# A change to a kernel

A Trainium2 kernel in raw Bass. Each change is traced through the code before it is run; then its result is given, and at the end why.

## The inputs

From the reference program:

~~~python
D_MODEL = 1024
BATCH = 1
SEQ = 256
DEPTH = 1
EPS = 1e-6
NEG_INF = -1e30
FORCE_BONUS = 1e4
NSA_HEADS = 8
NSA_KV_GROUPS = 2
NSA_HPG = NSA_HEADS // NSA_KV_GROUPS
NSA_HEAD_DIM = 64
CMP_BLOCK = 32
CMP_STRIDE = 16
CMP_HIDDEN = 128
SEL_BLOCK = 64
SEL_TOPK = 16
N_LOCAL_FORCED = 2
WINDOW = 512
SEL_Q_CHUNK = 64
Q_BLOCK = 128
MLA_HEADS = 8
MLA_Q_LORA = 256
MLA_KV_LORA = 128
MLA_NOPE_DIM = 64
MLA_ROPE_DIM = 32
MLA_V_DIM = 64
ROPE_THETA = 10000.0
PEER_HEADS = 8
PEER_N_KEYS = 128
PEER_N_EXPERTS = PEER_N_KEYS * PEER_N_KEYS
PEER_QUERY_DIM = 256
PEER_TOPK = 16
PEER_TOKEN_CHUNK = 256
NSA_Q_W = NSA_HEADS * NSA_HEAD_DIM
NSA_KV_W = NSA_KV_GROUPS * NSA_HEAD_DIM
NSA_GATE_W = 3 * NSA_HEADS
MLA_OUT_W = MLA_HEADS * MLA_V_DIM
IN_SPLITS = (NSA_Q_W, NSA_KV_W, NSA_KV_W, NSA_KV_W, NSA_KV_W, NSA_KV_W, NSA_KV_W, NSA_GATE_W,
             MLA_Q_LORA, MLA_KV_LORA, MLA_ROPE_DIM, D_MODEL, D_MODEL)
IN_WIDTH = sum(IN_SPLITS)
~~~

The reference program's inputs, by name, type and shape:

~~~text
x: float32 [1, 256, 1024]
positions: int32 [1, 256]
norm1_g: float32 [1, 1024]
w_in: float32 [1, 1024, 3768]
nsa_cmp_pos_k: float32 [1, 32, 64]
nsa_cmp_w1_k: float32 [1, 2048, 128]
nsa_cmp_w2_k: float32 [1, 128, 64]
nsa_cmp_pos_v: float32 [1, 32, 64]
nsa_cmp_w1_v: float32 [1, 2048, 128]
nsa_cmp_w2_v: float32 [1, 128, 64]
mla_q_norm_g: float32 [1, 256]
mla_kv_norm_g: float32 [1, 128]
mla_w_uq: float32 [1, 256, 768]
mla_w_ukv: float32 [1, 128, 1024]
w_branch_nsa: float32 [1, 512, 1024]
w_branch_mla: float32 [1, 512, 1024]
w_out: float32 [1, 1024, 1024]
norm2_g: float32 [1, 1024]
peer_w_query: float32 [1, 1024, 2048]
peer_sub_keys_1: float32 [1, 128, 128]
peer_sub_keys_2: float32 [1, 128, 128]
peer_expert_down: float32 [1, 16384, 1024]
peer_expert_up: float32 [1, 16384, 1024]
norm_f_g: float32 [1024]
~~~

## The kernel

This version passes the check below. Parts that the changes do not touch are left out, as marked.

~~~python
from contextlib import ExitStack
import numpy as np
import concourse.bass as bass
from concourse import mybir
F32 = mybir.dt.float32
U32 = mybir.dt.uint32
I32 = mybir.dt.int32
ALU = mybir.AluOpType
ACT = mybir.ActivationFunctionType
AXX = mybir.AxisListType.X
P = 128
DM = 1024
TOK = 256
NT = TOK // P
KC = DM // P
HD = 64
# ... lines 17 to 24 left out
LOWEST = -3e38
# ... lines 26 to 39 left out
MLA_W = 416
# ... lines 41 to 44 left out
        self.eng, self.sem, self.n, self.turn = eng, sem, 0, 0
# ... lines 46 to 54 left out
def bc(ap, dims):
    return bass.AP(ap.tensor, ap.offset, [list(ap.ap[0])] + [list(d) for d in dims])
# ... lines 57 to 65 left out
def block_program(nc, a, out):
    ctx = ExitStack()
    with ctx:
        def sb(name, words, dt=F32):
            return ctx.enter_context(nc.sbuf_tensor(name, [P, words], dt))
        def sem(name):
            return ctx.enter_context(nc.semaphore(name))
        region_q = sb("region_q", 16384)
        region_w = sb("region_w", 16384)
        x_sb = sb("x_sb", 2048)
        gates = sb("gates", 4096)
        xT = sb("xT", 2048)
        oT = sb("oT", 2048)
        dn_spare = sb("dn_spare", 1024)
        pool_bd = sb("pool_bd", 6400)
        ident = sb("ident", 128)
        skT = sb("skT", 256)
        g1c = sb("g1c", 8)
        g2c = sb("g2c", 8)
        gmc = sb("gmc", 3)
        stat = sb("stat", 64)
        io16 = sb("io16", 16)
        o_mla1 = sb("o_mla1", 512)
        banks = [ctx.enter_context(nc.psum_tensor(f"bank{i}", [P, 512], F32)) for i in range(4)]
        xn_ps = ctx.enter_context(nc.psum_tensor("xn_ps", [P, DM], F32))
        banks += [xn_ps[:, 0:512], xn_ps[:, 512:DM]]
        banks += [ctx.enter_context(nc.psum_tensor(f"bank{i}", [P, 512], F32)) for i in (6, 7)]
        def view(t, at, *dims):
            n = int(np.prod(dims))
            v = t[:, at:at + n]
            if len(dims) == 2:
                return v.rearrange("p (a b) -> p a b", a=dims[0])
            if len(dims) == 3:
                return v.rearrange("p (a b c) -> p a b c", a=dims[0], b=dims[1])
            return v
        xs = view(x_sb, 0, 2, 1024)
        gt = view(gates, 0, 2, 2048)
        xTv = view(xT, 0, 8, 256)
        gfb = view(xT, 0, 1024)
        oTv = view(oT, 0, 8, 256)
        win = [view(region_q, 4096 * b, 4096) for b in range(2)]
        xsum1, xsum2 = view(dn_spare, 0, 4, P), view(dn_spare, 512, 4, P)
        wsum1, wsum2 = view(x_sb, 0, 4, 256), view(x_sb, 1024, 4, 256)
        def chunk(c):
            return win[c % 2][:, 0:8 * CHUNKS[c][1]].rearrange("p (k n) -> p k n", k=KC)
        at = [8192]
        def in_q(*dims):
            v = view(region_q, at[0], *dims)
# ... lines 114 to 117 left out
        S_sb = [in_q(2, 256) for _ in range(2)]
        P_sb = [in_q(2, 256) for _ in range(2)]
        PT_sb = [in_q(512) for _ in range(2)]
        o_nsa = [in_q(512) for _ in range(2)]
        o_tmp = in_q(512)
        sk_in = o_tmp[:, 0:256]
        Sc = o_tmp[:, 256:512]
        assert at[0] <= 16384
        wq = view(region_q, 0, KC, 2048)
        wbn = view(region_w, 0, 4, 1024)
        wbm = view(region_w, 4096, 4, 1024)
        wo = view(region_w, 8192, KC, 1024)
        at[0] = 4096
        def in_w(*dims):
            v = view(region_w, at[0], *dims)
            at[0] += int(np.prod(dims))
            return v
        w_uqn = in_w(2, NH, HD)
        mlaT = in_w(3, 256)
        rope = in_w(2, 12, 32)
        w_uk = in_w(NH, HD)
        w_uq, w_ukv = view(region_w, 0, 2, NH * QKW), view(region_w, 2 * NH * QKW, NH, 2 * HD)
        w1 = [in_w(16, P) for _ in range(2)]
        kvc = [in_w(256) for _ in range(2)]
        kk = [[in_w(256) for _ in range(2)] for _ in range(2)]
        blk = [in_w(16, 32) for _ in range(2)]
        assert at[0] <= 14336
        km = view(region_w, 14336, 8, 256).rearrange("p (j e) n -> p j e n", e=2)
        at[0] = 2 * NH * QKW + NH * 2 * HD
        mla_tok = in_w(2, MLA_W)
        ropt = [in_w(12, 16) for _ in range(2)]
        trig = in_w(2, 2, 16)
        ang = in_w(5, 32)
# ... lines 151 to 157 stand in the diff
        at[0] = 0
        def in_b(*dims):
            v = view(pool_bd, at[0], *dims)
            at[0] += int(np.prod(dims))
            return v
        qT = in_b(4, 256)
        keyT = [in_b(256) for _ in range(2)]
        val = [in_b(2, P) for _ in range(2)]
# ... lines 166 to 169 left out
        nsag = sb("nsag", 48)
        kcT = sb("kcT", 32)
        biasC = sb("biasC", 256)
        maskC = sb("maskC", 32)
        blkmask = sb("blkmask", 8)
        PTc = sb("PTc", 256)
        coef = sb("coef", 64)
        sums = sb("sums", 56)
        mxs = sb("mxs", 8)
# ... lines 179 to 191 left out
        soft, cof = (in_b(STEPS * TOP) for _ in range(2))
# ... lines 193 to 197 left out
        top_i = sb("top_i", 32, U32)
        pos_i = sb("pos_i", 16, U32)
        ab_i = sb("ab_i", 32, U32)
        chosen = sb("chosen", STEPS * TOP, U32)
        pos_i32 = sb("pos_i32", 2, I32)
        x_in = [sem(f"x_in{t}") for t in range(2)]
        win_in = [sem(f"win_in{b}") for b in range(2)]
        win_q_in = sem("win_q_in")
        win0_in = [sem(f"win0_in{k}") for k in range(KC)]
        win1_in = [sem(f"win1_in{h}") for h in range(2)]
        g1_in = sem("g1_in")
        vec_in, mla_w_in, mla_w_packed, cmp_w_in, g2_in, sk_sem, pos_in = (sem(n) for n in (
            "vec_in", "mla_w_in", "mla_w_packed", "cmp_w_in", "g2_in", "sk_sem", "pos_in"))
        wbn_in, wbm_in, wo_in, wq_in, gf_in = (sem(n) for n in ("wbn_in", "wbm_in", "wo_in", "wq_in", "gf_in"))
        wq01_in = sem("wq01_in")
        kk_in, wo_late_in = sem("kk_in"), sem("wo_late_in")
        clear = sem("clear")
        id_ready, mask_ready, const_ready = sem("id_ready"), sem("mask_ready"), sem("const_ready")
# ... lines 216 to 222 stand in the diff
        mt_mm, mt_cp = sem("mt_mm"), sem("mt_cp")
        g_mm, g_act, g_dve, gate_ready = sem("g_mm"), sem("g_act"), sem("g_dve"), sem("gate_ready")
        xsum_ready, wsum_ready = sem("xsum_ready"), sem("wsum_ready")
        x_back = [sem(f"x_back{t}") for t in range(2)]
        j_mm = sem("j_mm")
# ... lines 228 to 232 left out
        hid_mm, hid_u, hid_t, hid_ready = sem("hid_mm"), sem("hid_u"), sem("hid_t"), sem("hid_ready")
# ... lines 234 to 254 left out
        own_dve, own_act, own_pool = sem("own_dve"), sem("own_act"), sem("own_pool")
        UNITS = [(kind, t, j) for kind in ("sel", "win", "mla") for t in range(2) for j in range(4)]
        def heads(kind, j):
            return (2 * j, 2 * j + 1) if kind == "mla" else (j, 4 + j)
        HALVES = (slice(0, HD), slice(HD, P))
# ... lines 260 to 265 left out
        def x_part(t, kh):
            return xTv[:, 4 * kh:4 * kh + 4, t * P:(t + 1) * P]
        def w_part(c, kh, nh):
            return chunk(4 + c)[:, 4 * kh:4 * kh + 4, 256 * nh:256 * nh + 256]
        def gate_part(c, t, nh):
            return gt[:, t, 512 * c + 256 * nh:512 * c + 256 * nh + 256]
# ... lines 272 to 275 left out
        def xt_bank(t, half):
            return ((2, 3), (0, 1))[t][half]
# ... lines 278 to 290 left out
            return table[:, bass.ds(s * TOP + k, 1)]
        def expert_bank(s, half):
            return 2 * tile_of(s) + half
        w_in = a["w_in"]
        tok_rows = [slice(t * P, (t + 1) * P) for t in range(2)]
# ... lines 296 to 301 stand in the diff
        RSTD, GELU_C2, GELU_S1, HALF = 18, 36, 38, 40
        def per_token(what, t):
            return stat[:, what + t:what + t + 1]
        cols = [slice(half * 512, (half + 1) * 512) for half in range(2)]
        def up_row(n, at=slice(0, DM)):
            low, slot, _ = up_place(n)
# ... lines 308 to 313 left out
        def _(sp):
            def load_chunk(c):
                c0, n = CHUNKS[c]
                if c == 0:
                    for k in range(KC):
                        sp.dma_start(chunk(0)[:, k, :], w_in[k * P:(k + 1) * P, c0:c0 + n]).then_inc(win0_in[k], 16)
                    return
                if c == 1:
                    for half in range(2):
                        sp.dma_start(chunk(1)[:, :, 256 * half:256 * (half + 1)],
# ... lines 324 to 329 left out
                if c != 3:
                    sp.dma_start(chunk(c), w_in[:, c0:c0 + n].rearrange("(k p) n -> p k n", p=P)).then_inc(win_in[c % 2], 16)
                    return
                pairs = chunk(c).rearrange("p k (j g c) -> p k j g c", j=4, g=2)
                for g in range(2):
                    for k in range(KC):
                        sp.dma_start(pairs[:, k, :, g, :], w_in[k * P:(k + 1) * P, 256 * g:256 * (g + 1)].rearrange(
                            "p (j c) -> p j c", j=4)).then_inc(win_q_in, 16)
            for t in range(2):
                sp.dma_start(xs[:, t, :], a["x"][tok_rows[t], :]).then_inc(x_in[t], 16)
            load_chunk(0)
            load_chunk(1)
            sp.wait_ge(win0_in[KC - 1], 16)
# ... lines 343 to 347 left out
            for c in range(2):
                sp.dma_start(w2kd[:, c * HD:(c + 1) * HD], a["w2k"]).then_inc(cmp_w_in, 16)
            sp.dma_start(w2v, a["w2v"]).then_inc(cmp_w_in, 16)
            for v in range(2):
                sp.wait_ge(a_cp, 3 + v)
                for g in range(2):
                    rows = slice(g * HD, (g + 1) * HD)
                    sp.dma_start(kk[v][g][0:HD, :], kvc[v][rows, :]).then_inc(kk_in, 16)
                    sp.dma_start(kk[v][g][HD:P, 0:TOK - 1], kvc[v][rows, 1:TOK]).then_inc(kk_in, 16)
# ... lines 357 to 374 left out
            for t in range(2):
                sp.dma_start(xs[:, t, :], a["x"][tok_rows[t], :]).then_inc(x_back[t], 16)
# ... lines 377 to 381 left out
            sp.dma_start(gfb, a["norm_f_g"].rearrange("(o n) -> o n", o=1).broadcast_to([P, DM])).then_inc(gf_in, 16)
            sp.wait_ge(out_ready, 1)
            sp.dma_start(out[tok_rows[0], :], xs[:, 0, :]).then_inc(out_sem, 16)
            for half in range(2):
                sp.wait_ge((out_ready, out_act)[half], (2, 1)[half])
                sp.dma_start(out[tok_rows[1], cols[half]], out1(half)).then_inc(out_sem, 16)
            sp.wait_ge(out_sem, 48)
        @block.gpsimd
        def _(pool):
            own = Steps(pool, own_pool)
            pool.dma_start(g1c[:, :], a["norm1_g"].rearrange("o (k p) -> p (o k)", p=P), allow_slow_non_contiguous=True).then_inc(g1_in, 16)
            pool.dma_start(g2c[:, :], a["norm2_g"].rearrange("o (k p) -> p (o k)", p=P), allow_slow_non_contiguous=True).then_inc(g2_in, 16)
            own.link(pool.memset(ident[:, :], 0.0))
            pool.affine_select(out=ident[:, :], in_=ident[:, :], compare_op=ALU.not_equal, fill=1.0, base=0,
                               pattern=[[-1, P]], channel_multiplier=1).then_inc(id_ready, 1)
            def rstd(dst, src, n):
                own.link(pool.tensor_scalar(out=dst, in0=src, scalar1=1.0 / n, scalar2=EPS, op0=ALU.mult, op1=ALU.add))
                return pool.tensor_tensor(out=dst, in0=dst, in1=stat[:, 63:64], op=ALU.pow)
            own.link(pool.memset(stat[:, 63:64], -0.5))
            for t in range(2):
                pool.wait_ge(ssq[t], 2)
                both = stat[:, 2 + t:3 + t]
                own.link(pool.tensor_scalar(out=both, in0=stat[:, t:t + 1], scalar1=stat[:, 12 + t:13 + t], scalar2=EPS, op0=ALU.add, op1=ALU.add))
                pool.tensor_tensor(out=both, in0=both, in1=stat[:, 63:64], op=ALU.pow).then_inc(rstd1, 1)
# ... lines 406 to 421 left out
            for h in range(NH - 1, -1, -1):
# ... lines 423 to 427 left out
                if h == 3:
                    for t in range(2):
                        for part, width in enumerate((256, 128)):
                            pool.wait_ge(ssq_mla, 2 * t + part + 1)
                            rstd(stat[:, 8 + 2 * t + part:9 + 2 * t + part], stat[:, 4 + 2 * t + part:5 + 2 * t + part], width).then_inc(rstd_mla, 1)
# ... lines 433 to 454 left out
                    last = pool.tensor_tensor(out=out_[:, k, :], in0=in0[:, k, :], in1=in1[:, k, :], op=op)
                return last
            pool.wait_ge(xt_cp, 4)
            add(xsum1, x_part(1, 0), x_part(1, 1)).then_inc(xsum_ready, 1)
            pool.wait_ge(xsum_ready, 1)
# ... lines 460 to 467 stand in the diff
                    pool.wait_ge(g_mm, PARTS * c - 2)
                add(wsum1, w_part(c, 0, 1), w_part(c, 0, 0), ALU.subtract).then_inc(wsum_ready, 1)
                pool.wait_ge(wsum_ready, 4 * c + 1)
                add(wsum2, w_part(c, 1, 1), wsum1, ALU.subtract).then_inc(wsum_ready, 1)
                add(w_part(c, 0, 1), w_part(c, 1, 1), w_part(c, 0, 1), ALU.subtract).then_inc(wsum_ready, 1)
# ... lines 473 to 479 left out
            def rstd_h(t):
                pool.wait_ge(ssq2, 2 * t + 2)
                own.link(pool.tensor_tensor(out=stat[:, 16 + t:17 + t], in0=stat[:, 32 + 2 * t:33 + 2 * t],
                                            in1=stat[:, 33 + 2 * t:34 + 2 * t], op=ALU.add))
                of_h = per_token(RSTD, t)
                own.link(rstd(of_h, stat[:, 16 + t:17 + t], DM))
# ... lines 486 to 533 left out
            for n in range(RING, STEPS * SLOTS):
                if n == SLOTS:
                    rstd_h(1)
                if n == 10 * SLOTS:
                    pool.wait_ge(ssq3, 1)
                    rstd(stat[:, 26:27], stat[:, 24:25], DM).then_inc(rstd3, 1)
                up(n)
                for _ in range(2):
# ... lines 542 to 545 left out
            own.link(pool.tensor_tensor(out=stat[:, 27:28], in0=stat[:, 28:29], in1=stat[:, 29:30], op=ALU.add))
            pool.tensor_tensor(out=stat[:, 27:28], in0=stat[:, 27:28], in1=stat[:, 63:64], op=ALU.pow).then_inc(rstd3, 1)
        @block.scalar
        def _(act):
            own = Steps(act, own_act)
            def copy(out_, in_, scale=1.0):
                return act.activation(out_, in_, ACT.Copy, scale=scale)
            for t in range(2):
# ... lines 554 to 577 stand in the diff
                               accum_out=stat[:, 4 + 2 * t:5 + 2 * t]).then_inc(ssq_mla, 1)
                act.activation(rope[:, t, 8:12, :], mla_tok[:, t, 256:384].rearrange("p (a b) -> p a b", a=4), ACT.Square,
                               accum_out=stat[:, 5 + 2 * t:6 + 2 * t]).then_inc(ssq_mla, 1)
            a_unit(2, kvc[0]).then_inc(a_cp, 1)
            a_unit(3, kvc[1]).then_inc(a_cp, 1)
            a_unit(4, keyT[0]).then_inc(a_cp, 1)
            for t in range(2):
                a_unit(5 + t, val[0][:, t, :]).then_inc(a_cp, 1)
            a_unit(7, keyT[1]).then_inc(a_cp, 1)
            for t in range(2):
                a_unit(8 + t, val[1][:, t, :], P)
                act.activation(nsag[:, t * 24:(t + 1) * 24], banks[6 + (8 + t) % 2][:, P:P + 24], ACT.Tanh, scale=0.5).then_inc(a_cp, 1)
# ... lines 590 to 596 stand in the diff
                for e, rows in enumerate(HALVES):
                    last = copy(dst[rows, 2 * n:2 * n + 2, e, :], pairs[rows], scale)
                last.then_inc(j_act, 1)
            act.wait_ge(clear, 1)
            for b in range(2):
# ... lines 602 to 606 left out
            for j in range(4):
                a_unit(10 + j, qT[:, j, :], scale=HD ** -0.5).then_inc(a_cp, 1)
            for t, b in enumerate((1, 4)):
                act.wait_ge(pe_mm, t + 1)
                src = banks[b][:, 0:384].rearrange("p (a b) -> p a b", a=3)
                for quad in range(4):
                    rows, e = slice(32 * quad, 32 * (quad + 1)), 1 - quad // 2
                    copy(qm[rows, quad % 2::2, e, tok_rows[t]], src[rows, 0:2, :], mla_scale)
                    last = copy(km[rows, quad % 2::2, e, tok_rows[t]], bc(src[rows, 2, 0:1], [[0, 2], [1, P]]))
                last.then_inc(pe_cp, 1)
            def gate_copy(c):
                act.wait_ge(g_mm, PARTS * c + 1)
                copy(gate_part(c, 1, 1), product(PARTS * c)).then_inc(g_act, 1)
            def gate_tanh(c):
                for t in (1, 0):
                    act.wait_ge(g_dve, 6 * c + 6 - t)
                    block_ = gt[:, t, 512 * c:512 * (c + 1)]
                    act.activation(block_, block_, ACT.Tanh, scale=0.5).then_inc(gate_ready, 1)
            gate_copy(0)
            act.wait_ge(hid_u, 1)
            act.activation(cmpw[:, 2, :], cmpw[:, 1, :], ACT.Tanh, scale=GELU_S).then_inc(hid_t, 1)
            act.wait_ge(kc_mm, 2)
            act.wait_ge(const_ready, 1)
            copy(kcT[0:HD, 0:16], banks[2][0:HD, 0:16])
            copy(kcT[HD:P, 16:32], banks[2][HD:P, 16:32]).then_inc(kc_cp, 1)
# ... lines 632 to 637 left out
            for n, (kind, t, j) in enumerate(UNITS):
# ... lines 639 to 641 left out
                for e, h in enumerate(heads(kind, j)):
                    act.wait_ge(s_max, 2 * n + e + 1)
                    at_sum = (n // 4) * 8 + h
                    act.activation(P_sb[n % 2][:, e, 0:K], S_sb[n % 2][:, e, 0:K], ACT.Exp,
                                   bias=mxs[:, 2 * (n % 2) + e:2 * (n % 2) + e + 1], scale=-1.0,
# ... lines 647 to 656 left out
            for b in range(4):
                act.wait_ge(ot_mm, b + 1)
                t, part = b % 2, b // 2
                copy(oTv[:, 4 * part:4 * part + 4, tok_rows[t]], banks[b][:, :].rearrange("p (a b) -> p a b", a=4)).then_inc(ot_cp, 1)
            def mergedT_copy(t):
                for half in range(2):
                    act.wait_ge(mg_mm, 2 * t + half + 1)
                    copy(xTv[:, 4 * half:4 * half + 4, tok_rows[t]],
                         banks[mg_bank(t, half)][:, :].rearrange("p (a b) -> p a b", a=4), 0.5).then_inc(mg_cp, 1)
            def square_h(t):
                for half in range(2):
                    act.wait_ge(h_ready, 2 * t + half + 1)
                    at_sum = 32 + 2 * t + half
                    act.activation(mla_gate(t, half), xs[:, t, cols[half]], ACT.Square, accum_out=stat[:, at_sum:at_sum + 1]).then_inc(ssq2, 1)
            def scaledT_copy(t):
                act.wait_ge(g2_in, 16)
                for half in range(2):
                    act.wait_ge(xt2_mm, 2 * t + half + 1)
                    for k in range(4):
                        last = copy(oTv[:, 4 * half + k, tok_rows[t]], banks[xt2_bank(t, half)][:, k * P:(k + 1) * P],
                                    g2c[:, 4 * half + k:4 * half + k + 1])
                    last.then_inc(xt2_cp, 1)
            def back_copy():
                for half in range(2):
                    act.wait_ge(back_mm, half + 1)
                    own.mark(copy(xn1[:, cols[half]], banks[xt2_bank(1, half)][:, :]))
            def fill_xn1():
                own.wait()
                act.wait_ge(dn_used, NH * SLOTS)
                for half in range(2):
                    copy(xn_ps[:, cols[half]], xn1[:, cols[half]]).then_inc(xn_in, 1)
            def first_query_copy():
                act.wait_ge(q_mm, 1)
                copy(q_T[:, 0:P], first_qT[0]).then_inc(qt_cp, 1)
            def query_copy(p):
                act.wait_ge(q_mm, p + 2)
                copy(q_tok, banks[6][:, 0:256]).then_inc(q_cp, 1)
            def queryT_copy(p):
                act.wait_ge(qt_mm, p)
                copy(q_T, banks[6][:, 256:512]).then_inc(qt_cp, 1)
            def softmax_exp(p):
                act.wait_ge(top_ready, p + 1)
                act.activation(of_step(soft, p), ts_v, ACT.Exp, bias=d_stat[:, 0:1], scale=per_token(RSTD, tile_of(p)),
                               accum_out=d_stat[:, 1:2]).then_inc(exp_ready, 1)
            def gelu_tanh(s):
                act.wait_ge(poly_ready, s + 1)
                act.activation(gel[:, 1, :], gel[:, 0, :], ACT.Tanh, scale=per_token(GELU_S1, tile_of(s))).then_inc(tanh_ready, 1)
            def diagonal(k, s):
# ... lines 705 to 708 left out
                act.activation(diag[:, k, :], ident[:, :], ACT.Copy, scale=of_slot(cof, s, k)).then_inc(diag_ready, 1)
# ... lines 710 to 720 left out
            for s in range(LAST):
# ... lines 722 to 730 left out
                if s == NH + 1:
                    act.wait_ge(hy_ready, 1)
                    act.activation(gt[:, 1, 0:DM], xs[:, 0, :], ACT.Square, accum_out=stat[:, 24:25]).then_inc(ssq3, 1)
# ... lines 734 to 746 left out
            act.activation(gt[:, 1, cols[0]], banks[expert_bank(LAST, 0)][:, :], ACT.Square, scale=float(DM ** -0.5),
                           accum_out=stat[:, 28:29]).then_inc(ssq3, 1)
            act.wait_ge(hg_ready, 1)
            act.wait_ge(rstd3, 2)
            copy(out1(1), out1(1), stat[:, 27:28]).then_inc(out_act, 1)
        @block.vector
# ... lines 753 to 785 stand in the diff
                dve.tensor_scalar(out=ang[:, 4, 16 * t:16 * t + 16], in0=ang[:, 0, 0:16], scalar1=stat[:, 30 + t:31 + t],
                                  scalar2=None, op0=ALU.mult).then_inc(own_dve, 1)
            own.n += 2
            dve.wait_ge(own_dve, own.n)
            two_pi = 2.0 * np.pi
# ... lines 791 to 804 left out
            for e in range(2):
                for k in range(2):
                    dve.tensor_copy(w_uqn[:, k, :, :].rearrange("p (j e) c -> p j e c", e=2)[:, :, 1 - e, :],
                                    w_uq[:, k, :].rearrange("p (j e c) -> p j e c", e=2, c=QKW)[:, :, e, 0:HD]).then_inc(mla_w_packed, 1)
                dve.tensor_copy(w_uk.rearrange("p (j e) c -> p j e c", e=2)[:, :, 1 - e, :],
                                w_ukv.rearrange("p (j e) c -> p j e c", e=2)[:, :, e, 0:HD]).then_inc(mla_w_packed, 1)
            dve.wait_ge(vec_in, 32)
            for t in range(2):
                dve.wait_ge(mt_mm, t + 1)
# ... lines 814 to 819 stand in the diff
                    dve.tensor_tensor(out=blk[v][:, :, 16 * g:16 * g + 15],
                                      in0=bc(kk[v][g][:, 0:1], [[2, 16], [16, 15]]),
                                      in1=bc(pos_row[:, v, 0:1], [[1, 16], [0, 15]]), op=ALU.add).then_inc(blk_ready, 1)
            dve.wait_ge(trig_ready, 1)
            dve.wait_ge(j_mm, 3)
            dve.wait_ge(ssq_mla, 4)
            for t in range(2):
                src = bc(mla_tok[:, t, 384:385], [[0, 4], [1, ROPE]])
# ... lines 828 to 834 left out
                cos = bc(trig[:, 0, t, 0:1], [[0, 12], [1, 16]])
                sin = bc(trig[:, 1, t, 0:1], [[0, 12], [1, 16]])
# ... lines 837 to 850 left out
            def gate_sum(q):
# ... lines 852 to 859 left out
                if i == 4:
                    at_ = 512 * c + 256
                    other = bass.AP(gates, at_, [[4096, P], [2048 - 256, 2], [1, 256]])
                    dve.tensor_tensor(out=gt[:, :, at_:at_ + 256], in0=bc(product(q), [[0, 2], [1, 256]]), in1=other, op=ALU.add).then_inc(g_dve, 1)
# ... lines 864 to 869 left out
            link(dve.tensor_copy(cmpw[:, 0, :], banks[5][:, 0:64]))
            link(dve.tensor_tensor(out=cmpw[:, 1, :], in0=cmpw[:, 0, :], in1=cmpw[:, 0, :], op=ALU.mult))
            link(dve.tensor_scalar(out=cmpw[:, 1, :], in0=cmpw[:, 1, :], scalar1=GELU_C, scalar2=1.0, op0=ALU.mult, op1=ALU.add))
            dve.tensor_tensor(out=cmpw[:, 1, :], in0=cmpw[:, 1, :], in1=cmpw[:, 0, :], op=ALU.mult).then_inc(hid_u, 1)
            gate_sum(3)
            dve.wait_ge(hid_t, 1)
            link(dve.scalar_tensor_tensor(out=cmpw[:, 3, :], in0=cmpw[:, 2, :], scalar=1.0, in1=cmpw[:, 0, :], op0=ALU.add, op1=ALU.mult))
            link(dve.tensor_scalar(out=cmpw[:, 4, :], in0=cmpw[:, 3, :], scalar1=0.5, scalar2=None, op0=ALU.mult))
            dve.tensor_copy(hvrep.rearrange("p (g j n) -> p g j n", g=2, j=4),
                            bc(cmpw[:, 4, 32:33], [[16, 2], [0, 4], [1, 16]])).then_inc(hid_ready, 1)
            gate_sum(4)
            dve.wait_ge(kc_cp, 1)
            dve.tensor_tensor(out=VBD.rearrange("p (h d) -> p h d", h=NH), in0=bc(banks[2][:, 64:65], [[0, NH], [1, HD]]),
                              in1=bc(blkmask[:, 0:1], [[1, NH], [0, HD]]), op=ALU.mult).then_inc(vbd_ready, 1)
            dve.wait_ge(a_cp, 10)
            link(dve.tensor_scalar(out=nsag[:, :], in0=nsag[:, :], scalar1=0.5, scalar2=0.5, op0=ALU.mult, op1=ALU.add))
            gate_sum(5)
            def heads_scaled(dst, src, scal):
                return dve.tensor_tensor(out=dst.rearrange("p (h d) -> p h d", h=NH), in0=src.rearrange("p (h d) -> p h d", h=NH),
                                         in1=bc(scal, [[1, NH], [0, HD]]), op=ALU.mult)
            for t in range(2):
# ... lines 891 to 895 left out
                dve.tensor_tensor(out=sc3, in0=sc3, in1=bc(coef[:, 32:33], [[1, NH], [0, 16]]), op=ALU.subtract).then_inc(sc_max, 1)
# ... lines 897 to 916 left out
            def combine(gi):
                kind, t, _ = UNITS[4 * gi]
# ... lines 919 to 931 left out
            for n in range(N + 3):
# ... lines 933 to 939 left out
                if n < N:
# ... lines 941 to 945 left out
                    for e, h in enumerate(heads(kind, j)):
                        bias = maskM[:, t * P:t * P + K] if kind == "mla" else biasN[:, h, t * P:t * P + K]
                        m = 2 * (n % 2) + e
                        dve.tensor_tensor_reduce(out=S_sb[n % 2][:, e, 0:K], in0=banks[e][:, 0:K], in1=bias,
                                                 scale=-1.0, scalar=-LOWEST, op0=ALU.add, op1=ALU.min, accum_out=mxs[:, m:m + 1]).then_inc(s_max, 1)
# ... lines 951 to 971 left out
            def scaledT_copy(half):
                dve.wait_ge(xt2_mm, half + 1)
                dve.tensor_tensor(out=oTv[:, 4 * half:4 * half + 4, tok_rows[0]],
                                  in0=banks[xt2_bank(0, half)][:, :].rearrange("p (a b) -> p a b", a=4),
                                  in1=bc(g2c[:, 4 * half:4 * half + 1], [[1, 4], [0, P]]), op=ALU.mult).then_inc(xt2_cp, 1)
# ... lines 977 to 1169 left out
            for s in range(2):
                for k in range(SLOTS):
# ... lines 1172 to 1194 left out
                    if s == 0 and k == SLOTS - 1:
                        for _ in picking:
# ... lines 1197 to 1253 left out
            dve.tensor_tensor_reduce(out=gt[:, 1, cols[1]], in0=xs[:, 1, cols[1]], in1=xs[:, 1, cols[1]], scale=1.0 / DM, scalar=EPS,
                                     op0=ALU.mult, op1=ALU.add, accum_out=stat[:, 29:30]).then_inc(ssq3, 1)
            dve.tensor_tensor(out=out1(1), in0=xs[:, 1, cols[1]], in1=gfb[:, cols[1]], op=ALU.mult).then_inc(hg_ready, 1)
# ... lines 1257 to 1259 left out
            dve.tensor_scalar(out=out1(0), in0=out1(0), scalar1=stat[:, 27:28], scalar2=None,
                              op0=ALU.mult).then_inc(out_ready, 1)
        @block.tensor
        def _(pe):
            idn = ident[:, :]
            def mm(out_, lhsT, rhs, start=True, stop=True):
                return pe.matmul(out_, lhsT, rhs, start=start, stop=stop)
# ... lines 1267 to 1283 stand in the diff
                if u >= 2:
                    pe.wait_ge(a_cp, u - 1)
                unit[0] += 1
                return banks[6 + u % 2]
            def transposed(w, rows):
                b = a_bank()
                for k in range(KC):
                    last = mm(b[:, 0:TOK], rows(w[:, k, :]), xTv[:, k, :], k == 0, k == KC - 1)
                return last.then_inc(a_mm, 1)
            def by_token(w, t, c0, n):
                b = a_bank()
                for k in range(KC):
                    last = mm(b[:, 0:n], xTv[:, k, tok_rows[t]], w[:, k, c0:c0 + n], k == 0, k == KC - 1)
# ... lines 1297 to 1300 left out
            def gate_step(upto):
                while gate_done[0] < upto:
                    q, k = gate_done[0] // FACTORS, gate_done[0] % FACTORS
                    c, i = q // PARTS, q % PARTS
                    if k == 0:
# ... lines 1306 to 1311 left out
                        if q < 2:
                            pe.wait_ge(a_cp, 13 + q)
# ... lines 1314 to 1319 left out
                    last = mm(product(q), left[:, k, :], right[:, k, :], k == 0, k == FACTORS - 1)
                    if k == FACTORS - 1:
                        last.then_inc(g_mm, 1)
                    gate_done[0] += 1
            for t in range(2):
# ... lines 1325 to 1336 stand in the diff
                transposed(chunk(1), lambda w, b=b: w[:, b * P:(b + 1) * P])
            for t in range(2):
                by_token(chunk(1), t, 384, P)
            for t in range(2):
                pe.wait_ge(mla_scaled, 2 * t + 2)
                for b in range(3):
                    last = tr(banks[2 + t][:, b * P:(b + 1) * P], mla_tok[:, t, b * P:(b + 1) * P])
                last.then_inc(mt_mm, 1)
            arrived(2)
            transposed(chunk(2), lambda w: w[:, 0:P])
            for t in range(2):
                by_token(chunk(2), t, P, P + 24)
# ... lines 1349 to 1355 stand in the diff
                for e in range(2):
                    pr = 2 * b + e
                    for k in range(2):
                        last = mm(banks[b][:, e * 256:(e + 1) * 256], w_uqn[:, k, 2 * pr:2 * pr + 2, :].rearrange("p h c -> p (h c)"), mlaT[:, k, :], k == 0, k == 1)
                last.then_inc(j_mm, 1)
            for t in range(2):
                for k in range(2):
                    last = mm(banks[4][:, t * 256:(t + 1) * 256], mlaT[:, k, tok_rows[t]], w_uq[:, k, :].rearrange("p (h c) -> p h c", h=NH)[:, :, HD:QKW], k == 0, k == 1)
            last.then_inc(j_mm, 1)
            for n, b in enumerate((5, 2)):
                for e in range(2):
                    pr = 2 * n + e
                    last = mm(banks[b][:, e * 256:(e + 1) * 256], w_uk[:, 2 * pr:2 * pr + 2, :].rearrange("p h c -> p (h c)"), mlaT[:, 2, :])
                last.then_inc(j_mm, 1)
            for t, b in enumerate((3, 0)):
                if t == 1:
                    pe.wait_ge(j_act, 1)
                else:
                    pe.wait_ge(sk_cp, 1)
                mm(banks[b][:, :], mlaT[:, 2, tok_rows[t]], w_ukv[:, :, HD:2 * HD]).then_inc(j_mm, 1)
            pe.wait_ge(win_q_in, 16 * 2 * KC)
            for j in range(4):
                transposed(chunk(3), lambda w, j=j: w[:, j * P:(j + 1) * P])
            for t, b in enumerate((1, 4)):
# ... lines 1380 to 1382 left out
                for c in range(3):
                    last = tr(banks[b][:, c * P:(c + 1) * P], rope[:, t, 4 * c:4 * c + 4, :].rearrange("p a b -> p (a b)"))
# ... lines 1385 to 1388 left out
            for v in range(2):
                for l in range(16):
                    last = mm(banks[5][:, 32 * v:32 * v + 32], w1[v][:, l, :], blk[v][:, l, :], l == 0, l == 15)
# ... lines 1392 to 1397 left out
            mm(banks[2][:, 0:32], w2kd, cmpw[:, 4, 0:32]).then_inc(kc_mm, 1)
            mm(banks[2][:, 64:128], hvrep, w2v).then_inc(kc_mm, 1)
# ... lines 1400 to 1402 left out
            for t in range(2):
# ... lines 1404 to 1406 left out
                for j in range(4):
                    last = mm(by_group[:, :, j, :], qT[:, j, tok_rows[t]], kcT[:, :].rearrange("p (g n) -> p g n", g=2))
# ... lines 1409 to 1411 left out
            for t in range(2):
                pe.wait_ge(pc_ready, t + 1)
                tr(banks[3][:, t * P:(t + 1) * P], Sc[:, t * P:(t + 1) * P]).then_inc(ptc_mm, 1)
# ... lines 1415 to 1417 left out
            for t in range(2):
                pe.wait_ge(ptc_cp, t + 1)
                mm(banks[4 + t][:, :], PTc[:, t * P:(t + 1) * P], VBD).then_inc(oc_mm, 1)
            def scores(n):
# ... lines 1422 to 1427 left out
                for e, rows in enumerate(HALVES):
                    if kind == "mla":
                        q_part, k_part = qm[:, j, 1 - e, tok_rows[t]], km[:, j, 1 - e, 0:K]
# ... lines 1431 to 1471 left out
            pe.wait_ge(a_cp, 14)
# ... lines 1473 to 1705 left out
~~~

## The check

Each version is built for the chip and then run in the instruction-level simulator with its race detector on. The run must end, and the outputs must be finite and agree with the reference within bounds. A version can fail by a data race, a semaphore race, a deadlock, NaN or inf, wrong values, a read of memory that it has not written, or a refusal by the build. The simulator fills memory that was never written with NaN and refuses most reads of bytes that still belong to an earlier tile.

## Change 1, to the kernel above

~~~diff
--- before.py
+++ after.py
@@ -151,7 +151,8 @@
         pos_row = in_w(2, 16)
         assert at[0] <= 4096
         w2kd, w2v, hvrep = sb("w2kd", P)[:, :], sb("w2v", HD)[:, :], sb("hvrep", P)[:, :]
-        cmpw = view(sb("cmpw", 320), 0, 5, 64)
+        cmpw_sb = sb("cmpw", 320)
+        cmpw, pos_nat = view(cmpw_sb, 0, 5, 64), view(cmpw_sb, 0, 2, P)[0:16]
         ring_dn = [gates[:, 0:1024], gates[:, 1024:2048], dn_spare[:, :], view(pool_bd, 5376, 1024)]
         ring_dn += [view(region_w, 1024 * r, 1024) for r in range(4)]
         ring_up = view(region_w, 4096, RING, 1024)
@@ -216,7 +217,7 @@
         sk_mm, sk_cp = sem("sk_mm"), sem("sk_cp")
         rstd1, rstd_mla, rstd2, rstd3 = (sem(n) for n in ("rstd1", "rstd_mla", "rstd2", "rstd3"))
         ssq = [sem(f"ssq_x{t}") for t in range(2)]
-        xn_ready, xn_act = sem("xn_ready"), sem("xn_act")
+        xr_cp, posv_in, rt_mm = sem("xr_cp"), sem("posv_in"), sem("rt_mm")
         xt_mm, xt_cp = sem("xt_mm"), sem("xt_cp")
         a_mm, a_cp = sem("a_mm"), sem("a_cp")
         ssq_mla, mla_scaled = sem("ssq_mla"), sem("mla_scaled")
@@ -296,6 +297,7 @@
         def mla_gate(t, half):
             return gt[:, t, DM + half * 512:DM + (half + 1) * 512]
         xn1 = gt[:, 1, 0:DM]
+        raw = [gt[:, t, 0:DM].rearrange("p (k n) -> p k n", k=KC) for t in range(2)]
         def out1(half):
             return gt[:, 1, DM + half * 512:DM + (half + 1) * 512]
         first_qT = [banks[6][:, 0:P], banks[7][:, 256:256 + P]]
@@ -460,8 +462,7 @@
             add(xsum2, xsum1, x_part(0, 0), ALU.subtract).then_inc(xsum_ready, 1)
             pool.wait_ge(xsum_ready, 2)
             add(xsum4, x_part(0, 1), xsum2, ALU.subtract).then_inc(xsum_ready, 1)
-            pool.wait_ge(xn_ready, 2)
-            pool.wait_ge(xn_act, 2)
+            pool.wait_ge(xt_mm, 4)
             for c in range(4):
                 pool.wait_ge(win_in[c % 2], 16 * (2 + c // 2 - c % 2))
                 if c > 0:
@@ -554,24 +555,20 @@
                 act.wait_ge(x_in[t], 16)
                 act.activation(gt[:, t, DM + 512:2 * DM], xs[:, t, 512:DM], ACT.Square, scale=float(DM ** -0.5),
                                accum_out=stat[:, 12 + t:13 + t]).then_inc(ssq[t], 1)
-            for t in range(2):
-                act.wait_ge(rstd1, t + 1)
-                copy(gt[:, t, 512:DM], xs[:, t, 512:DM], stat[:, 2 + t:3 + t]).then_inc(xn_act, 1)
             act.dma_start(gmc[:, 0:2], a["mla_q_norm_g"].rearrange("o (k p) -> p (o k)", p=P), allow_slow_non_contiguous=True).then_inc(vec_in, 16)
             act.dma_start(gmc[:, 2:3], a["mla_kv_norm_g"].rearrange("o (k p) -> p (o k)", p=P), allow_slow_non_contiguous=True).then_inc(vec_in, 16)
             act.dma_start(pos_i32[:, :], a["positions"].rearrange("o (t p) -> p (o t)", p=P), allow_slow_non_contiguous=True).then_inc(pos_in, 16)
             for n, name in enumerate(("sub_keys_1", "sub_keys_2")):
                 act.dma_start(sk_in[:, n * P:(n + 1) * P], a[name]).then_inc(sk_sem, 16)
             for v, name in enumerate(("pos_k", "pos_v")):
-                for half in range(2):
-                    act.dma_start(pos_row[half * HD:(half + 1) * HD, v, :],
-                                   a[name].rearrange("(l h) d -> h d l", h=2)[half], allow_slow_non_contiguous=True).then_inc(pos_in, 16)
+                act.dma_start(pos_nat[:, v, :], a[name].rearrange("(l h) d -> l (h d)", h=2)).then_inc(posv_in, 16)
             def a_unit(u, dst, cols=None, scale=1.0):
                 act.wait_ge(a_mm, u + 1)
                 w = cols or dst.shape[-1]
                 return copy(dst, banks[6 + u % 2][:, 0:w], scale)
             for t in range(2):
-                a_unit(t, mla_tok[:, t, :]).then_inc(a_cp, 1)
+                act.wait_ge(rstd1, t + 1)
+                a_unit(t, mla_tok[:, t, :], scale=stat[:, 2 + t:3 + t]).then_inc(a_cp, 1)
             act.wait_ge(a_cp, 2)
             for t in range(2):
                 act.activation(rope[:, t, 0:8, :], mla_tok[:, t, 0:256].rearrange("p (a b) -> p a b", a=8), ACT.Square,
@@ -590,7 +587,8 @@
             act.wait_ge(ang_ready, 1)
             act.activation(trig[:, :, :, :], view_trig_in(ang), ACT.Sin).then_inc(trig_ready, 1)
             act.wait_ge(sk_mm, 1)
-            copy(skT[:, :], banks[3][:, 0:256]).then_inc(sk_cp, 1)
+            copy(skT[:, :], banks[3][:, 0:256])
+            copy(pos_row, banks[3][:, 256:288].rearrange("p (v l) -> p v l", v=2)).then_inc(sk_cp, 1)
             mla_scale = float(np.float32(QKW ** -0.5))
             def by_rows(dst, b, n, scale=1.0):
                 pairs = banks[b][:, :].rearrange("p (a b) -> p a b", a=2)
@@ -753,33 +751,37 @@
         def _(dve):
             own = Steps(dve, own_dve)
             link = own.link
-            def normed_half(t):
-                dve.wait_ge(rstd1, t + 1)
-                dve.tensor_scalar(out=gt[:, t, 0:512], in0=xs[:, t, 0:512], scalar1=stat[:, 2 + t:3 + t], scalar2=None,
-                                  op0=ALU.mult).then_inc(xn_ready, 1)
-            def normedT_copy(t, half):
+            def rawT_copy(t, half):
                 dve.wait_ge(xt_mm, 2 * t + half + 1)
-                dve.tensor_tensor(out=xTv[:, 4 * half:4 * half + 4, tok_rows[t]],
+                dve.tensor_tensor(out=raw[t][:, 4 * half:4 * half + 4, :],
                                   in0=banks[xt_bank(t, half)][:, :].rearrange("p (a b) -> p a b", a=4),
-                                  in1=bc(g1c[:, 4 * half:4 * half + 1], [[1, 4], [0, P]]), op=ALU.mult).then_inc(xt_cp, 1)
-            for t in range(2):
+                                  in1=bc(g1c[:, 4 * half:4 * half + 1], [[1, 4], [0, P]]), op=ALU.mult).then_inc(xr_cp, 1)
+            def normedT(t, half):
+                dve.wait_ge(rt_mm, t + 1)
+                dve.wait_ge(xr_cp, 2 * t + half + 1)
+                dve.tensor_tensor(out=xTv[:, 4 * half:4 * half + 4, tok_rows[t]], in0=raw[t][:, 4 * half:4 * half + 4, :],
+                                  in1=bc(banks[4 + t][:, 0:1], [[0, 4], [1, P]]), op=ALU.mult).then_inc(xt_cp, 1)
+            def square_x(t):
                 dve.wait_ge(x_in[t], 16)
                 dve.tensor_tensor_reduce(out=gt[:, t, DM:DM + 512], in0=xs[:, t, 0:512], in1=xs[:, t, 0:512], scale=1.0 / DM, scalar=0.0,
                                          op0=ALU.mult, op1=ALU.add, accum_out=stat[:, t:t + 1]).then_inc(ssq[t], 1)
-            normed_half(0)
+            square_x(0)
             dve.wait_ge(g1_in, 16)
-            normedT_copy(0, 0)
-            normed_half(1)
-            normedT_copy(0, 1)
             for half in range(2):
-                normedT_copy(1, half)
+                rawT_copy(0, half)
+            square_x(1)
+            for half in range(2):
+                rawT_copy(1, half)
+            for t in range(2):
+                for half in range(2):
+                    normedT(t, half)
             for t in range(2):
                 dve.wait_ge(rstd_mla, 2 * t + 2)
                 dve.tensor_scalar(out=mla_tok[:, t, 0:256], in0=mla_tok[:, t, 0:256], scalar1=stat[:, 8 + 2 * t:9 + 2 * t],
                                   scalar2=None, op0=ALU.mult).then_inc(mla_scaled, 1)
                 dve.tensor_scalar(out=mla_tok[:, t, 256:384], in0=mla_tok[:, t, 256:384], scalar1=stat[:, 9 + 2 * t:10 + 2 * t],
                                   scalar2=None, op0=ALU.mult).then_inc(mla_scaled, 1)
-            dve.wait_ge(pos_in, 80)
+            dve.wait_ge(pos_in, 16)
             dve.wait_ge(const_ready, 1)
             link(dve.tensor_copy(stat[:, 30:32], pos_i32[:, :]))
             for t in range(2):
@@ -814,6 +816,7 @@
                 dve.tensor_tensor(out=mlaT[:, :, tok_rows[t]], in0=banks[2 + t][:, 0:384].rearrange("p (a b) -> p a b", a=3),
                                   in1=bc(gmc[:, 0:1], [[1, 3], [0, P]]), op=ALU.mult).then_inc(mt_cp, 1)
             dve.wait_ge(kk_in, 8 * 16)
+            dve.wait_ge(sk_cp, 1)
             dve.wait_ge(mask_ready, 17)
             for v in range(2):
                 for g in range(2):
@@ -1267,17 +1270,16 @@
             def tr(out_, in_):
                 return pe.transpose(out_, in_, idn)
             pe.wait_ge(id_ready, 1)
-            def running(n):
-                for _ in range(n):
-                    mm(banks[0][:, 0:P], idn, idn)
-            def normedT(t):
+            def rawT(t):
+                pe.wait_ge(x_in[t], 16)
                 for half in range(2):
-                    pe.wait_ge((xn_ready, xn_act)[half], t + 1)
                     for k in range(4):
-                        last = tr(banks[xt_bank(t, half)][:, k * P:(k + 1) * P], gt[:, t, (4 * half + k) * P:(4 * half + k + 1) * P])
+                        last = tr(banks[xt_bank(t, half)][:, k * P:(k + 1) * P], xs[:, t, (4 * half + k) * P:(4 * half + k + 1) * P])
                     last.then_inc(xt_mm, 1)
-            running(6)
-            normedT(0)
+            def rstdT(t):
+                pe.wait_ge(rstd1, t + 1)
+                tr(banks[4 + t][:, 0:P], bc(stat[:, 2 + t:3 + t], [[0, P]])).then_inc(rt_mm, 1)
+            rawT(0)
             unit = [0]
             def a_bank():
                 u = unit[0]
@@ -1325,12 +1327,16 @@
                 b = a_bank()
                 for k in range(KC):
                     if t == 0 and k == 4:
-                        normedT(1)
-                    pe.wait_ge(xt_cp, 2 * t + k // 4 + 1)
+                        rawT(1)
+                    pe.wait_ge(xr_cp, 2 * t + k // 4 + 1)
                     if t == 0:
                         pe.wait_ge(win0_in[k], 16)
-                    last = mm(b[:, 0:MLA_W], xTv[:, k, tok_rows[t]], chunk(0)[:, k, :], k == 0, k == KC - 1)
+                    last = mm(b[:, 0:MLA_W], raw[t][:, k, :], chunk(0)[:, k, :], k == 0, k == KC - 1)
                 last.then_inc(a_mm, 1)
+                if t == 0:
+                    for of in range(2):
+                        rstdT(of)
+            pe.wait_ge(xt_cp, 4)
             for b in range(3):
                 if b % 2 == 0:
                     pe.wait_ge(win1_in[b // 2], 16)
@@ -1349,7 +1355,10 @@
             pe.wait_ge(sk_sem, 32)
             pe.wait_ge(mt_cp, 2)
             for n in range(2):
-                last = tr(banks[3][:, n * P:(n + 1) * P], sk_in[:, n * P:(n + 1) * P])
+                tr(banks[3][:, n * P:(n + 1) * P], sk_in[:, n * P:(n + 1) * P])
+            pe.wait_ge(posv_in, 32)
+            for v in range(2):
+                last = pe.transpose(banks[3][:, 256 + 16 * v:272 + 16 * v], pos_nat[:, v, :], ident[0:16, 0:16])
             last.then_inc(sk_mm, 1)
             pe.wait_ge(mla_w_packed, 6)
             for b in range(2):
~~~

### Trace

1. Hunks in order.
 - `cmpw_sb` gets a second view, `pos_nat`: [16, 2, 128], words 0–255.
 - Semaphores `xn_ready` and `xn_act` go; `xr_cp`, `posv_in` and `rt_mm` come.
 - `raw[t]` is a view of `gt[:, t, 0:DM]`, 8 by 128.
 - Pool guards `wsum` with `xt_mm` 4.
 - ACT drops the normalised copies, loads the `pos` tables into `pos_nat`, and scales `mla_tok` by `stat[:, 2 + t]`.
 - ACT copies `pos_row` out of bank 3 before `sk_cp`.
 - DVE gets `rawT_copy`, `normedT` and `square_x`; `pos_in` falls from 80 to 16.
 - DVE waits `sk_cp` 1 before `blk`.
 - PE transposes `xs`, transposes a broadcast of rstd into banks 4 and 5, and runs chunk 0 on `raw`.
 - PE transposes `pos_nat` into bank 3, columns 256–287.

2. Is the algebra kept? `rawT_copy` writes x·g1 with features on partitions. The chunk 0 matmul takes `raw[t][:, k, :]` as lhsT, so its output has tokens on partitions, and `scale=stat[:, 2 + t:3 + t]` multiplies each token by its rstd during the PSUM copy. That equals the old normalised product. For `xTv` the rstd must run along the free axis. `tr(banks[4 + t][:, 0:P], bc(stat[:, 2 + t:3 + t], [[0, P]]))` has in[j, i] = rstd[j], so out[i, j] = rstd[j] on every partition i. `bc(banks[4 + t][:, 0:1], [[0, 4], [1, P]])` repeats that row for four feature blocks. Values agree up to rounding.

3. Operand legality. The Trainium skill's PSUM page lets a VectorE instruction take at most one tensor input from PSUM. `rawT_copy` has a bank in `in0` and `g1c` (SBUF) in `in1`; `normedT` has `raw` (SBUF) and a bank. One each. The transpose's SBUF operands are fp32, and the zero step is on a free dimension, with dim 0 stepping one row of `stat`.

4. Start-up by hand. PE waits `id_ready`, then `rawT(0)` waits `x_in[0]` and fills banks 2 and 3, so `xt_mm` = 2. DVE runs `square_x(0)`, waits `g1_in`, then `rawT_copy(0, 0)` and `(0, 1)` wait `xt_mm` 1 and 2, so `xr_cp` = 2. DVE goes on to `square_x(1)`, needing only `x_in[1]`. PE at t=0: k=0..3 wait `xr_cp` 1; at k=4 `rawT(1)` fills banks 0 and 1, `xt_mm` = 4; k=4..7 wait `xr_cp` 2. DVE then copies t=1, `xr_cp` = 4.

5. Could the rstd chain close a cycle? Pool waits `ssq[t]` 2: one from ACT's square, one from `square_x(t)`. Neither depends on rstd. `square_x(1)` stands behind `rawT_copy(0, 1)`, which needs `rawT(0)` and `g1_in`. So `rstd1` reaches 2. PE then issues `rstdT(0)` and `rstdT(1)`, `rt_mm` = 2; t=1 waits `xr_cp` 3 and 4; after the loop it waits `xt_cp` 4. DVE's `normedT` needs `rt_mm` 1, 2 and its own `xr_cp`. ACT's `wait_ge(rstd1, t + 1)` precedes `a_unit(t)`, whose `a_mm` comes from PE without ACT's help. No cycle.

6. PSUM banks. Banks 2 and 3 are rewritten by the `mt_mm` transposes, after `mla_scaled`, which DVE increments after all four raw copies. Banks 0 and 1 are next written by `j_mm` matmuls, behind `xt_cp` 4. Bank 4 is read by `normedT(0, ·)` while PE may write bank 5: different banks. The later writes to 4 and 5 shown follow `xt_cp` 4. The open accumulation in bank 6 is interrupted by transposes into banks 0 and 1 only, so its written-bits survive. `running(6)` leaves with no semaphore attached.

7. Does anything overwrite `raw` while it is read? The squares write `gt[:, t, DM:2*DM]`, outside 0–1023. Gates for c = 0 and 1 land there: `gate_copy` waits `g_mm`, and the DVE sums write by `product(q)`, also after a `g_mm`. PE completes matmuls in program order according to the Trainium skill's TensorE page, and `xt_cp` 4 precedes the gate products, so chunk 0 matmuls and `normedT` are both done. `xsum1` and `xsum2` sit in `dn_spare`. The place of `xsum4` is in left-out lines; nothing printed puts it in `gates`.

8. `wsum1` and `wsum2` overlay `x_sb`. Readers of `xs` are now the PE transposes, ACT's and DVE's squares. Pool waited `ssq[t]` 2 for both t, and `xt_mm` 4 closes the transposes; `xt_cp` 4 was already awaited before. Is the loss of `xn_ready` and `xn_act` harmful? Their guarded reads, the normalising copies, are deleted with them. Printed lines hold no other use.

9. `pos_nat` content. Old: `pos_row[h*64+d, v, l]` = a[2l+h, d]. New: `"(l h) d -> l (h d)"` gives `pos_nat[l, v, h*64+d]` = a[2l+h, d], 16 rows of 128 contiguous words. The transpose of [16, 128] with `ident[0:16, 0:16]` gives [128, 16] at column 256+16v, so the same table. The copy of columns 256:288 as (v l) matches `pos_row` [P, 2, 16].

10. Timing of those bytes. Two DMAs of 16 each raise `posv_in` to 32, and PE waits for the full 32. `cmpw` is first written by DVE in the GELU block, after DVE's `sk_cp` 1; ACT incremented that after `sk_mm`, which follows the PE reads. So DMA, PE read and overwrite are chained.

11. Bank 3 around `sk`. PE waits `mt_cp` 2, so DVE has finished columns 0–383. Four transposes follow, the last raising `sk_mm`. ACT makes two copies and only the second has `sk_cp`. Could PE overwrite bank 3 while the first reads? ACT is strict FIFO and the second copy follows in the same stream; `kcT` is signalled the same way by the later of two copies. PE's wait `sk_cp` 1 then precedes the `w_ukv` matmul. The column sum 256 + 32 = 288 fits 512.

12. DVE's `sk_cp` wait: does ACT need something DVE does later? ACT first needs `ang_ready` (DVE incremented it earlier, going by where the angle code stands; the exact line is left out), then `sk_mm`, which needs `mt_cp` 2, sent just before. ACT's `sk_cp` does not depend on `blk_ready` in the lines shown. DVE waits `trig_ready` right afterwards anyway, which ACT sends earlier in its stream.

13. Counts. `pos_in` now has one DMA, 16; the wait is 16. `sk_sem` is unchanged at 32. `xt_cp` still totals 4 and `a_cp` is unchanged. One semaphore net is added; no SBUF is added, since `cmpw_sb` has the same 320 words. `pos_row` stays below word 4096 of `region_w`; its writer is now ACT, and its reader waits `sk_cp`.

14. Weighing. No fault is found on the printed lines. The riskiest new access is PE reading `raw[1]` for chunk 0 while `xt_cp` 4 already releases Pool; it is closed because gate writes into that region sit behind `g_mm`, issued later on PE. The residual risk is the unseen place of `xsum4`. The forecast is a pass.

Verdict before the run: it passes the check (chance of passing: 86 in 100).

### Result

The version passed the check. It also gave the right result on a Trainium2 chip.

## Why change 1 passed

A near version failed with a data race:

~~~text
RaceCondition: Single-core race (core 0)
WRITE(cmpw) without proper synchronization with prior op WRITE(cmpw) that updates posv_in to 16, but this WRITE only waited on posv_in >= 0. The prior op is SDMA packets on HWDGE queue of Activation (qActDynamicHW) engines 0,1,2,3,4,5,6,7,8,9,10,11,12,13,14,15 (#5 on engine 0).
Prior Instruction I-2587 : ACT DMACopy out=[dt.float32@cmpw_set:[[320, 16], [1, 128]]] in=[dt.float32@in_pos_k_set:[[128, 16], [1, 128]]] queue=qActDynamicHW mode=Copy oob_is_err=True cce_op=AluOpType.bypass single_packet=False ant_dge_precooked=True  update:S[posv_in]+=16
[cut]
~~~

From that version to this one:

~~~diff
--- before.py
+++ after.py
@@ -1356,5 +1356,8 @@
             pe.wait_ge(mt_cp, 2)
             for n in range(2):
-                last = tr(banks[3][:, n * P:(n + 1) * P], sk_in[:, n * P:(n + 1) * P])
+                tr(banks[3][:, n * P:(n + 1) * P], sk_in[:, n * P:(n + 1) * P])
+            pe.wait_ge(posv_in, 32)
+            for v in range(2):
+                last = pe.transpose(banks[3][:, 256 + 16 * v:272 + 16 * v], pos_nat[:, v, :], ident[0:16, 0:16])
             last.then_inc(sk_mm, 1)
             pe.wait_ge(mla_w_packed, 6)
~~~

The fragile spot is the double use of `cmpw_sb`: the `pos_k` and `pos_v` DMAs fill words 0–255 of 16 partitions as `pos_nat`, and the GELU block later writes the same words as `cmpw`.

The line that keeps it right is `pe.wait_ge(posv_in, 32)`. Two DMAs add 16 each, and by the Trainium skill's DMA page only the full increment means that the data has landed. PE then transposes `pos_nat` and raises `sk_mm`. ACT copies `pos_row` and raises `sk_cp`. DVE waits `sk_cp` 1 long before `cmpw[:, 0, :]`.

The near version lacks exactly that wait and the two transposes. Its `sk_mm` still ran to DVE through `sk_cp`, but carried nothing from the DMAs. The message reports a `WRITE(cmpw)` that "only waited on posv_in >= 0" after I-2587, the `pos_k` DMA. The later writer is cut; it is likely `link(dve.tensor_copy(cmpw[:, 0, :], banks[5][:, 0:64]))`. The deciding rule, that an engine's write to bytes which an earlier DMA of ACT's queue writes needs a wait that covers that DMA, comes from the message. By the code, `pos_row` there would also have taken leftover `mla_tok` transposes from bank 3 (not run separately).

The trace in hindsight. The forecast was right. Step 10 decided it: it traced `posv_in` 32 through PE, ACT and DVE to the overwrite, the chain that the near version lacked. Step 14 nevertheless ranked `raw[1]` as riskiest.

Step 5 is false in "without ACT's help" for unit 1: `rstdT` stands before it on PE and waits `rstd1`, which needs ACT's squares through `ssq[t]`. Those squares stand earlier on ACT, so there is still no cycle.

Step 8 holds but is incomplete: Pool's old waits kept `wsum` from overwriting `x_sb` before the normalising copies had read it, and the step leaves out PE's waits before the old transposes, which are removed too.

Steps 7 and 12 rested partly on left-out lines (`xsum4`, `ang_ready`), and step 11 took completion from FIFO order. The pass shows no checker fault there.

To carry over. When a DMA landing area is overlaid on a buffer that compute writes later, follow the DMA's full semaphore count through each engine to that first overwrite, since for a DMA issued by ACT, as here, a chain in which no wait covers the DMA orders nothing about it.
